# A change to a kernel

A Trainium2 kernel in Tile for eight cores. Each change is traced through the code before it is run; then its result is given, and at the end why.

## The inputs

From the reference program:

~~~python
D_MODEL = 1024
BATCH = 1
SEQ = 512
DEPTH = 2
N_Q_HEADS = 8
N_KV_HEADS = 2
Q_PER_KV = N_Q_HEADS // N_KV_HEADS
HEAD_DIM = 64
WINDOW = 128
ATTN_BLOCK = 128
ATTN_Q_WIDTH = N_Q_HEADS * HEAD_DIM
ATTN_KV_WIDTH = N_KV_HEADS * HEAD_DIM
N_RET_HEADS = 8
RET_KEY_DIM = 32
RET_VAL_DIM = 64
RET_CHUNK = 128
RET_QK_WIDTH = N_RET_HEADS * RET_KEY_DIM
RET_V_WIDTH = N_RET_HEADS * RET_VAL_DIM
D_FF_DENSE = 2816
N_EXPERTS = 8
TOP_K = 2
D_FF_EXPERT = 1408
N_DENSE_LAYERS = (DEPTH + 1) // 2
N_MOE_LAYERS = DEPTH // 2
IN_SIZES = (ATTN_Q_WIDTH, ATTN_KV_WIDTH, ATTN_KV_WIDTH,
            RET_QK_WIDTH, RET_QK_WIDTH, RET_V_WIDTH, RET_V_WIDTH, RET_V_WIDTH,
            2 * D_MODEL)
IN_WIDTH = sum(IN_SIZES)
DEEPNORM_ALPHA = (2 * DEPTH) ** 0.25
DEEPNORM_BETA = (8 * DEPTH) ** -0.25
LN_EPS = 1e-5
GN_EPS = 1e-5
NEG_INF = -1e30
kernel_name = 'hybrid_swa_retention_moe_deepnorm'
~~~

The reference program's inputs, by name, type and shape, before any split over the cores:

~~~text
x: bfloat16 [1, 512, 1024]
ln_emb_g: bfloat16 [1024]
ln_emb_b: bfloat16 [1024]
w_in: bfloat16 [2, 1024, 4864]
b_gate: bfloat16 [2, 2048]
sink_logits: bfloat16 [2, 8]
decay_fwd: bfloat16 [2, 8]
decay_bwd: bfloat16 [2, 8]
w_o_attn: bfloat16 [2, 512, 1024]
w_o_ret: bfloat16 [2, 512, 1024]
w_out: bfloat16 [2, 1024, 1024]
ln1_g: bfloat16 [2, 1024]
ln1_b: bfloat16 [2, 1024]
ffn_w1: bfloat16 [1, 1024, 2816]
ffn_w3: bfloat16 [1, 1024, 2816]
ffn_w2: bfloat16 [1, 2816, 1024]
router_w: bfloat16 [1, 1024, 8]
router_b: bfloat16 [1, 8]
moe_w1: bfloat16 [1, 8, 1024, 1408]
moe_w3: bfloat16 [1, 8, 1024, 1408]
moe_w2: bfloat16 [1, 8, 1408, 1024]
ln2_g: bfloat16 [2, 1024]
ln2_b: bfloat16 [2, 1024]
~~~

## The kernel

This version passes the check below.

~~~python
import math
import ml_dtypes
import numpy as np
from concourse import mybir
import concourse.bass as bass
G8 = [list(range(8))]
A = mybir.AluOpType
F = mybir.ActivationFunctionType
BF = mybir.dt.bfloat16
F32 = mybir.dt.float32
AX = mybir.AxisListType
CORES = ("core_a", "core_b", "hbm")
ALPHA = 4.0 ** 0.25
EPS = 1e-5
def input_shard_spec():
    return {
        "x": (None, CORES, None),
        "sink_logits": (None, CORES),
        "decay_fwd": (None, CORES),
        "decay_bwd": (None, CORES),
        "ffn_w1": (None, None, CORES),
        "ffn_w3": (None, None, CORES),
        "ffn_w2": (None, CORES, None),
        "moe_w1": (None, None, None, CORES),
        "moe_w3": (None, None, None, CORES),
        "moe_w2": (None, None, CORES, None),
    }
def _tables():
    bf = ml_dtypes.bfloat16
    eye = np.eye(128)
    cen = np.zeros((128, 128))
    one64 = np.zeros((128, 128))
    for h in range(2):
        s = slice(64 * h, 64 * h + 64)
        cen[s, s] = np.eye(64) - 1.0 / 64
        one64[s, s] = 1.0 / 64
    onesD = np.full((128, 128), 1.0 / 1024)
    fold = np.zeros((128, 128))
    for p in range(128):
        fold[p, 64 + p % 64] = 1.0
    ahi = np.float32(np.asarray(ALPHA, bf))
    cst = np.concatenate([eye, cen, one64, onesD, fold, ahi * eye, (ALPHA - ahi) * eye], axis=1).astype(bf)
    q = np.arange(128)[:, None]
    kk = np.arange(384)[None, :]
    dist = np.abs(kk - 128 - q)
    ali = np.stack([np.where(dist <= 128, -8.0 * 2.0 ** -(h + 1) * dist, -1e30) for h in range(8)]).astype(bf)
    j = np.arange(128)[:, None]
    u = np.arange(512)[None, :]
    df = u - j
    db = j + 384 - u
    dif = np.concatenate([np.maximum(df, 0), np.maximum(db, 0)], axis=1).astype(np.float16)
    msk = np.concatenate([df >= 0, db > 0], axis=1).astype(bf)
    gsel = np.zeros((128, 1408))
    for e in range(8):
        gsel[e, 176 * e:176 * e + 176] = 1.0
    return cst, ali, dif, msk, gsel.astype(bf)
def kernel(tc, ins, outs):
    nc = tc.nc
    V, S, P, T, SP = nc.vector, nc.scalar, nc.gpsimd, nc.tensor, nc.sync
    out = outs[0]
    pid = nc.partition_id()
    cst_np, ali_np, dif_np, msk_np, gsel_np = _tables()
    cst_d = nc.inline_tensor(cst_np, name="cst_tab")
    ali_d = nc.inline_tensor(ali_np, name="ali_tab")
    dif_d = nc.inline_tensor(dif_np, name="dif_tab")
    gsel_d = nc.inline_tensor(gsel_np[0:8], name="gsel_tab")
    msk_d = nc.inline_tensor(msk_np, name="msk_tab")
    def LD(gate, **kw):
        return after(SP.dma_start(**kw), gate)
    def after(dma, ins_):
        if ins_ is not None:
            tc.add_manual_dep(
                dma.ins, ins_.ins.name,
                mybir.DependencyInfo(mybir.DependencyClass.Sync, mybir.DependencyReason.DATA), reason="load order")
        return dma
    fixed = {"PE": False, "ACT": False}
    last = {}
    def chain(eng, ins_):
        if fixed[eng] and eng in last:
            tc.add_manual_dep(
                ins_.ins, last[eng].ins.name,
                mybir.DependencyInfo(mybir.DependencyClass.NoSync, mybir.DependencyReason.SCHED_ONLY), reason="queue order")
        last[eng] = ins_
        return ins_
    def MM(*a, **kw):
        return chain("PE", T.matmul(*a, **kw))
    def TP(*a):
        return chain("PE", T.transpose(*a))
    def ACT(*a, **kw):
        return chain("ACT", S.activation(*a, **kw))
    def CP(*a):
        return chain("ACT", S.copy(*a))
    def sigmoid(dst, src, tmp, nbias=0.0):
        ACT(tmp, src, F.Exp, bias=nbias, scale=-1.0)
        ACT(tmp, tmp, F.Ln, bias=1.0)
        ACT(dst, tmp, F.Exp, scale=-1.0)
    import contextlib
    with contextlib.ExitStack() as st:
        cp = st.enter_context(tc.sbuf_pool(name="const", bufs=1))
        wp = st.enter_context(tc.sbuf_pool(name="weights", bufs=1))
        ap = st.enter_context(tc.sbuf_pool(name="acts", bufs=1))
        kp = st.enter_context(tc.sbuf_pool(name="work", bufs=1))
        pp = st.enter_context(tc.psum_pool(name="ps", bufs=1))
        def psum(dt=F32, cols=512, tag="b"):
            return pp.tile([128, cols], dt, name=tag, tag=tag, bufs={"b": 5, "g": 2, "z": 1}[tag])
        def hcols(ap, h):
            return ap.rearrange("p (r t) -> p r t", r=8)[:, :, 32 * h:32 * h + 32]
        xin = ap.tile([64, 1024], BF, name="xin")
        SP.dma_start(out=xin[:], in_=ins["x"][0])
        cst = cp.tile([128, 7, 128], BF, name="cst")
        S.dma_start(out=cst[:].rearrange("p a b -> p (a b)"), in_=cst_d[:, :])
        eye, cen, one64, onesD, fold, ahi, alo = [cst[:, i, :] for i in range(7)]
        lnp = cp.tile([128, 10, 8], BF, name="lnp")
        prow = cp.tile([16, 128], BF, name="prow")
        P.dma_start(out=prow[0:8, :], in_=ins["ln_emb_g"].rearrange("(k p) -> k p", k=8))
        P.dma_start(out=prow[8:16, :], in_=ins["ln_emb_b"].rearrange("(k p) -> k p", k=8))
        prow2 = cp.tile([68, 128], BF, name="prow2")
        sc = cp.tile([128, 3, 2], BF, name="sc")
        rbb = cp.tile([64, 8], BF, name="rbb")
        rw = cp.tile([128, 8, 8], BF, name="rw")
        def load_win(l, gate=None):
            w = wp.tile([128, 8, 768], BF, name=f"win{l}")
            src = ins["w_in"][l]
            def sect(a, b, s):
                return src[:, a:b].rearrange("(k p) (s c) -> p k s c", k=8, s=s)
            LD(gate, out=w[:, :, 0:64], in_=src[:, bass.ds(pid * 64, 64)].rearrange("(k p) c -> p k c", k=8))
            s2 = src[:, 768:1280].rearrange("(k p) (s c) -> p k s c", k=8, s=2)
            for s in range(2):
                LD(gate, out=w[:, :, 128 * s + 64:128 * s + 96],
                             in_=src[:, bass.ds(pid * 32 + (768 + 256 * s), 32)].rearrange("(k p) c -> p k c", k=8))
            for s in range(2):
                LD(gate, out=w[:, :, 128 + 128 * s:192 + 128 * s],
                             in_=src[:, bass.ds((pid // 4) * 64 + (512 + 128 * s), 64)].rearrange("(k p) c -> p k c", k=8))
            for s in range(3):
                LD(gate, out=w[:, :, 320 + 64 * s:384 + 64 * s],
                             in_=src[:, bass.ds(pid * 64 + (1280 + 512 * s), 64)].rearrange("(k p) c -> p k c", k=8))
            return w
        def load_wgate(l, w, gate):
            src = ins["w_in"][l]
            for s in range(2):
                LD(gate, out=w[:, :, 512 + 128 * s:640 + 128 * s],
                             in_=src[:, bass.ds(pid * 128 + (2816 + 1024 * s), 128)].rearrange("(k p) c -> p k c", k=8))
        win0 = load_win(0)
        for i, nm in enumerate(("ln1_g", "ln1_b", "ln2_g", "ln2_b")):
            SP.dma_start(out=prow2[16 * i:16 * i + 16, :], in_=ins[nm].rearrange("l (k p) -> (l k) p", k=8))
        SP.dma_start(out=prow2[64:68, :], in_=ins["b_gate"].rearrange("l (s c) -> (l s) c", s=2)[:, bass.ds(pid * 128, 128)])
        for i, nm in enumerate(("sink_logits", "decay_fwd", "decay_bwd")):
            SP.dma_start(out=sc[:, i, :], in_=ins[nm].rearrange("a b -> (a b)").partition_broadcast(128))
        SP.dma_start(out=rbb[:], in_=ins["router_b"].rearrange("a b -> (a b)").partition_broadcast(64))
        SP.dma_start(out=rw[:], in_=ins["router_w"][0].rearrange("(k p) e -> p k e", k=8))
        S.preload_act_table_set("natural_log_exp_and_others")
        def lnexp(gi, bi, eng=V):
            lnx = kp.tile([128, 2, 8, 32], BF, name="lnx", bufs=2)
            eng.tensor_copy(lnx[:, 0, :, :], lnp[:, gi, :].unsqueeze(2).to_broadcast([128, 8, 32]))
            eng.tensor_copy(lnx[:, 1, :, :], lnp[:, bi, :].unsqueeze(2).to_broadcast([128, 8, 32]))
            return lnx
        def ln(zb, lnx, name, res):
            def wt(nm, dt=BF, shape=(128, 8, 32)):
                return kp.tile(list(shape), dt, name=nm, bufs=2)
            xo = ap.tile([128, 8, 32], BF, name=name)
            st1 = psum()
            for k in range(8):
                MM(st1[:, 0:32], lhsT=onesD, rhs=zb[:, k, :], start=(k == 0), stop=(k == 7))
            zc = wt("zc")
            V.tensor_tensor(zc[:], zb[:], st1[:, 0:32].unsqueeze(1).to_broadcast([128, 8, 32]), A.subtract)
            sq = wt("sq")
            V.tensor_tensor(sq[:], zc[:], zc[:], A.mult)
            zg = wt("zg")
            V.tensor_tensor(zg[:], zc[:], lnx[:, 0, :, :], A.mult)
            yield
            st2 = psum()
            for k in range(8):
                MM(st2[:, 0:32], lhsT=onesD, rhs=sq[:, k, :], start=(k == 0), stop=(k == 7))
            lv = wt("lv", F32, (128, 32))
            ACT(lv[:], st2[:, 0:32], F.Ln, bias=EPS)
            rs = wt("rs", BF, (128, 32))
            ACT(rs[:], lv[:], F.Exp, scale=-0.5)
            xn = wt("xn")
            V.tensor_tensor(xn[:], zg[:], rs[:].unsqueeze(1).to_broadcast([128, 8, 32]), A.mult)
            V.tensor_tensor(xo[:], xn[:], lnx[:, 1, :, :], A.add)
            res.append(xo)
        def drain(g):
            for _ in g:
                pass
        def residual(pz, xs):
            for i, a in enumerate((ahi, alo)):
                MM(pz, lhsT=a, rhs=xs[:].rearrange("p k t -> p (k t)"), start=(i == 0), stop=False)
        def warm(n):
            ps = psum()
            for _ in range(n):
                MM(ps[:], lhsT=eye, rhs=cst[:, 0:4, :].rearrange("p a b -> p (a b)"), start=True, stop=True)
        def exchange(dst, src, how, pat):
            with tc.collective(replica_groups=G8, shared_outs=[dst], sems=1) as cc:
                (rv,) = cc.sems
                inc = cc.remote_dma_broadcast_einops(dst, src, remote_sem=rv, **{how: pat})
                trig = cc.last_trigger
                cc.wait_inc(rv, inc, acquire=[dst])
            return trig
        def gather_x(xs, h):
            xt = ap.tile([128, 8, 256], BF, name=f"xT{h}")
            trig = exchange(xt[:], xs[:].rearrange("p k t -> p (k t)"), "repeat", "R p f -> S p R f")
            return xt[:].rearrange("p r (k t) -> p r k t", k=8), trig
        def mixer(l, xT, xs, win, wo, wout, bg, mid=None):
            def proj(ps, cs, h, rows=128):
                for k in range(8):
                    MM(hcols(ps[0:rows, :], h), lhsT=win[:, k, cs], rhs=xh[h][:, :, k, :], start=(k == 0), stop=(k == 7))
            fixed["PE"] = fixed["ACT"] = True
            xh = [xT[0]()]
            pq = [psum(), psum()]
            pg, pgt0 = psum(tag="g"), psum(tag="g")
            GATE = [slice(512, 640), slice(640, 768)]
            for ti in range(2):
                proj(pq[ti], slice(128 * ti, 128 * ti + 96), 0, 96)
            next(bg, None)
            proj(pg, slice(384, 512), 0)
            next(bg, None)
            proj(pgt0, GATE[0], 0)
            drain(bg)
            xh.append(xT[1]())
            qk = []
            for ti in range(2):
                proj(pq[ti], slice(128 * ti, 128 * ti + 96), 1, 96)
                t = ap.tile([96, 512], BF, name=f"qk{ti}")
                (CP if ti else V.tensor_copy)(t[:], pq[ti][0:96, :])
                qk.append(t)
            qT, kT = qk
            proj(pg, slice(384, 512), 1)
            tg = kp.tile([128, 512], F32, name="th", bufs=2)
            sigmoid(tg[:], pg[:], tg[:])
            af, ab, rsc = [], [], []
            for J in range(4):
                ps = psum()
                MM(ps[:], lhsT=kT[64:96, 128 * J:128 * J + 128], rhs=qT[64:96, :], start=True, stop=True)
                rsc.append(ps)
            for J in range(4):
                a = ap.tile([128, 512], BF, name=f"af{J}", tag=f"t{J}")
                V.tensor_tensor(a[:, 128 * J:], rsc[J][:, 128 * J:], dec[l][:, 0:512 - 128 * J], A.mult)
                b = ap.tile([128, 512], BF, name=f"ab{J}", tag=f"t{J + 4}")
                w = 128 * (J + 1)
                V.tensor_tensor(b[:, 0:w], rsc[J][:, 0:w], dec[l][:, 512 + 384 - 128 * J:512 + 384 - 128 * J + w], A.mult)
                af.append(a)
                ab.append(b)
            pv = psum()
            for tt in range(4):
                for k in range(8):
                    for r in range(2):
                        for h in range(2):
                            o = 64 * r + 32 * h
                            MM(pv[o:o + 32, 128 * tt:128 * tt + 128], lhsT=xh[h][:, 2 * tt + r, k, :], rhs=win[:, k, 256:384], start=(k == 0), stop=(k == 7), tile_position=(0, o))
            v = ap.tile([128, 4, 128], BF, name="v")
            CP(v[:].rearrange("p a b -> p (a b)"), pv[:])
            gs = ap.tile([128, 8, 2, 64], BF, name="gs", tag="xin")
            def gate_sig(pgt, gi):
                t = kp.tile([128, 512], F32, name="th", bufs=2)
                sigmoid(gs[:, :, gi, :], pgt[:].rearrange("p (s t) -> p s t", s=8), t[:].rearrange("p (s t) -> p s t", s=8), nbg[:, 2 * l + gi:2 * l + gi + 1])
            proj(pgt0, GATE[0], 1)
            asc = []
            for n in range(4):
                k0, k1 = max(0, n - 1), min(3, n + 1)
                w = 128 * (k1 - k0 + 1)
                ps = psum()
                o = 128 * (k0 - (n - 1))
                MM(ps[:, 0:w], lhsT=eye, rhs=ali[:, o:o + w], start=True, stop=False)
                MM(ps[:, 0:w], lhsT=qT[0:64, 128 * n:128 * n + 128], rhs=kT[0:64, 128 * k0:128 * k0 + w], start=False, stop=True)
                asc.append((ps, k0, w))
            mx = kp.tile([128, 4], F32, name="mx")
            for n in range(4):
                V.reduce_max(mx[:, n:n + 1], asc[n][0][:, 0:asc[n][2]], AX.X)
            nm = kp.tile([128, 4], F32, name="nm")
            V.tensor_scalar(nm[:], mx[:], -0.125, nsk[:, l:l + 1], A.mult, A.min)
            sg = ap.tile([128, 512], BF, name="sg")
            V.tensor_tensor(sg[:], tg[:], pg[:], A.mult)
            gate_sig(pgt0, 0)
            py = psum()
            for i in range(4):
                MM(py[0:64, 128 * i:512], lhsT=v[:, i, 64:128], rhs=af[i][:, 128 * i:512], start=(i == 0), stop=(i == 3))
                J = 3 - i
                MM(py[64:128, 0:128 * (J + 1)], lhsT=v[:, J, 64:128], rhs=ab[J][:, 0:128 * (J + 1)], start=(i == 0), stop=(i == 3))
            yb = kp.tile([128, 512], BF, name="yb")
            sq = kp.tile([128, 512], BF, name="ysq")
            lv = kp.tile([128, 512], F32, name="ylv", tag="th", bufs=2)
            rs = kp.tile([128, 512], BF, name="yrs")
            gsg = kp.tile([128, 512], BF, name="gsg")
            yn = kp.tile([128, 512], BF, name="yn")
            hs = ap.tile([128, 512], BF, name="hs")
            C2 = [slice(0, 256), slice(256, 512)]
            for c in C2:
                CP(yb[:, c], py[:, c])
            pgt1 = psum(tag="g")
            proj(pgt1, GATE[1], 0)
            pc = psum()
            for c in C2:
                MM(pc[:, c], lhsT=cen, rhs=yb[:, c], start=True, stop=True)
            for c in C2:
                ACT(sq[:, c], pc[:, c], F.Square)
            proj(pgt1, GATE[1], 1)
            pvv = psum()
            for c in C2:
                MM(pvv[:, c], lhsT=one64, rhs=sq[:, c], start=True, stop=True)
            den = kp.tile([128, 4], F32, name="den")
            p = kp.tile([128, 4, 384], BF, name="p", tag="p")
            for n in range(4):
                ps, k0, w = asc[n]
                ACT(p[:, n, 0:w], ps[:, 0:w], F.Exp, bias=nm[:, n:n + 1], scale=0.125, accum_out=den[:, n:n + 1])
            es = kp.tile([128, 4], F32, name="es")
            ACT(es[:], nm[:], F.Exp, bias=sk[:, l:l + 1])
            for c in C2:
                ACT(lv[:, c], pvv[:, c], F.Ln, bias=EPS)
                ACT(rs[:, c], lv[:, c], F.Exp, scale=-0.5)
            warm(4)
            dn = kp.tile([128, 4], F32, name="dn")
            V.tensor_tensor(dn[:], den[:], es[:], A.add)
            rd = kp.tile([128, 4], F32, name="rd")
            V.reciprocal(rd[:], dn[:])
            pn = kp.tile([128, 4, 384], BF, name="pn")
            for n in range(4):
                w = asc[n][2]
                V.tensor_scalar(pn[:, n, 0:w], p[:, n, 0:w], rd[:, n:n + 1], None, A.mult)
            pT = []
            for half in range(2):
                pt = psum(BF, 1024)
                c0 = 0
                t = kp.tile([128, 640], BF, name=f"pTs{half}")
                for n in (2 * half, 2 * half + 1):
                    _, k0, w = asc[n]
                    pT.append((t, c0, k0, w // 128))
                    for c in range(w // 128):
                        TP(pt[:, c0:c0 + 128], pn[:, n, 128 * c:128 * c + 128], eye)
                        c0 += 128
                V.tensor_copy(t[:], pt[:, 0:640])
            for c in C2:
                V.tensor_tensor(gsg[:, c], rs[:, c], sg[:, c], A.mult)
                V.tensor_tensor(yn[:, c], pc[:, c], gsg[:, c], A.mult)
            po = psum()
            for n in range(4):
                t, c0, k0, nb = pT[n]
                for c in range(nb):
                    MM(po[0:64, 128 * n:128 * n + 128], lhsT=v[:, k0 + c, 0:64], rhs=t[:, c0 + 128 * c:c0 + 128 * c + 128], start=(c == 0), stop=(c == nb - 1))
            CP(hs[0:64, :], po[0:64, :])
            pf = psum()
            for c in C2:
                MM(pf[:, c], lhsT=fold, rhs=yn[:, c], start=True, stop=True)
                V.tensor_copy(hs[64:128, c], pf[64:128, c])
            hr = ap.tile([128, 8, 64], BF, name="hr")
            exchange(hr[:], hs[:].rearrange("p (s t) -> p s t", s=8), "rearrange", "R p S f -> S p R f")
            gate_sig(pgt1, 1)
            grec = ap.tile([128, 8, 128], BF, name="grec")
            first = exchange(grec[:], gs[:].rearrange("p s g t -> p s (g t)"), "rearrange", "R p S f -> S p R f")
            warm(5)
            if mid is not None:
                mid()
            grv = grec[:].rearrange("p r (g t) -> p r g t", g=2)
            lnx = lnexp(2 + l, 4 + l)
            pz = psum(tag="z")
            zv = pz[:].rearrange("p (d t) -> p d t", d=8)
            for h in range(2):
                for i, a in enumerate((ahi, alo)):
                    MM(zv[:, :, 32 * h:32 * h + 32], lhsT=a, rhs=xs[h][:], start=(h == 0 and i == 0), stop=False)
            mg = [kp.tile([128, 4, 64], BF, name=f"mg{i}") for i in range(2)]
            u1 = kp.tile([128, 8, 64], BF, name="u1")
            u2 = kp.tile([128, 8, 64], BF, name="u2")
            for half in range(2):
                ds = slice(4 * half, 4 * half + 4)
                pa, pr = psum(), psum()
                for d in range(4 * half, 4 * half + 4):
                    cs = slice(64 * (d % 4), 64 * (d % 4) + 64)
                    for i in range(8):
                        MM(pa[:, cs], lhsT=wo[0:64, i, 128 * d:128 * d + 128], rhs=hr[0:64, i, :], start=(i == 0), stop=(i == 7))
                        MM(pr[:, cs], lhsT=wo[64:128, i, 128 * d:128 * d + 128], rhs=hr[64:128, i, :], start=(i == 0), stop=(i == 7))
                V.tensor_tensor(u1[:, ds, :], pa[:, 0:256].rearrange("p (d t) -> p d t", d=4), grv[:, ds, 0, :], A.mult)
                V.tensor_tensor(u2[:, ds, :], pr[:, 0:256].rearrange("p (d t) -> p d t", d=4), grv[:, ds, 1, :], A.mult)
                V.tensor_tensor(mg[half][:], u1[:, ds, :], u2[:, ds, :], A.add)
            for k in range(8):
                for d in range(8):
                    MM(pz[:, 64 * d:64 * d + 64], lhsT=wout[:, k, 128 * d:128 * d + 128], rhs=mg[k // 4][:, k % 4, :], start=False, stop=(k == 7 and d == 7))
            def tail(h):
                zb = kp.tile([128, 8, 32], BF, name="zb", bufs=2)
                (CP if h == 0 else V.tensor_copy)(zb[:], zv[:, :, 32 * h:32 * h + 32])
                yield
                yield from ln(zb, lnx, f"xm{h}", xo)
            xo = []
            t0, t1 = tail(0), tail(1)
            next(t0)
            next(t1)
            warm(2)
            next(t0)
            next(t1)
            warm(3)
            drain(t0)
            xT0 = gather_x(xo[0], 0)
            drain(t1)
            xT1 = gather_x(xo[1], 1)
            warm(5)
            return xo, [xT0[0], xT1[0]], first, xT1[1]
        def ffn(up, n, rows, w2, xs, gi, bi, fill, sent):
            lnx = lnexp(gi, bi)
            xo = []
            def down(h, hid, bg):
                yrs = []
                for q in range(2):
                    ys = ap.tile([128, 8, 4, 32], BF, name=f"ys{q}")
                    g = 4 if n < 4 else 2
                    for d0 in range(0, 4, g):
                        pss = [psum() for _ in range(g)]
                        for part in ((0, n - 1), (n - 1, n)):
                            for i in range(g):
                                d = 4 * q + d0 + i
                                for k in range(*part):
                                    r = rows(k)
                                    MM(pss[i][:, 0:256], lhsT=w2[0:r, k, 128 * d:128 * d + 128], rhs=hid[k][0:r, :], start=(k == 0), stop=(k == n - 1))
                        for i in range(g):
                            (CP if i % 2 else V.tensor_copy)(ys[:, :, d0 + i, :], pss[i][:, 0:256].rearrange("p (s t) -> p s t", s=8))
                        next(bg, None)
                    yr = ap.tile([128, 8, 128], BF, name=f"yr{q}")
                    sent(h, q, exchange(yr[:], ys[:].rearrange("p s d t -> p s (d t)"), "rearrange", "R p S f -> S p R f"))
                    yrs.append(yr)
                return yrs
            def finish(h, yrs, last_half):
                pz = psum(tag="z")
                residual(pz[:, 0:256], xs[h])
                for q in range(2):
                    for r in range(8):
                        MM(pz[:, 128 * q:128 * q + 128], lhsT=eye, rhs=yrs[q][:, r, :], start=False, stop=(q == 1 and r == 7))
                zb = kp.tile([128, 8, 32], BF, name="zb", bufs=2)
                CP(zb[:].rearrange("p d t -> p (d t)"), pz[:, 0:256])
                yield
                yield from ln(zb, lnx, f"xa{h}", xo)
                yield from fill(h, xo[h])
            fixed["PE"] = fixed["ACT"] = True
            none = iter(())
            hid = [up(0, none), None]
            head = up(1, none, start=True)
            y0 = down(0, hid[0], none)
            bg = finish(0, y0, False)
            hid[1] = up(1, bg, head=head)
            y1 = down(1, hid[1], bg)
            drain(bg)
            return xo, finish(1, y1, True)
        def glu(ps, r, name, extra=None):
            pa, pb = ps[0:r, 0:256], ps[0:r, 256:512]
            t = kp.tile([128, 256], F32, name="tu", bufs=2)
            sigmoid(t[0:r, :], pa, t[0:r, :])
            u = kp.tile([128, 256], BF, name="glu_u", bufs=2)
            V.tensor_tensor(u[0:r, :], t[0:r, :], pa, A.mult)
            h = ap.tile([128, 256], BF, name=name, tag=f"t{name[3:]}" if name[:3] == "h0_" else name)
            if extra is None:
                V.tensor_tensor(h[0:r, :], u[0:r, :], pb, A.mult)
            else:
                u2 = kp.tile([128, 256], BF, name="glu_v", bufs=2)
                V.tensor_tensor(u2[0:r, :], u[0:r, :], pb, A.mult)
                V.tensor_tensor(h[0:r, :], u2[0:r, :], extra, A.mult)
            return h
        def upper(xT, w1, w3, n, rows, lead, gate=None):
            def mm(ps, h, j, w):
                r = rows(j)
                for k in range(8):
                    MM(ps[0:r, 256 * w:256 * w + 256], lhsT=(w1, w3)[w][:, k, 128 * j:128 * j + r], rhs=xT[h][:, :, k, :], start=(k == 0), stop=(k == 7))
            def act(ps, h, j):
                ex = None
                if gate is not None:
                    pG = psum()
                    gate(pG, h, j)
                    ex = pG[:, 0:256]
                return glu(ps, rows(j), f"h{h}_{j}", ex)
            def up(h, bg, start=False, head=None):
                if start:
                    ps = psum()
                    mm(ps, h, 0, 0)
                    mm(ps, h, 0, 1)
                    return ps
                lag = 0 if gate is None else (2 if h == 0 else 1)
                out_, wait = [], []
                for j in range(n):
                    if j == 0 and head is not None:
                        ps = head
                    else:
                        ps = psum()
                        mm(ps, h, j, 0)
                        if j > lead:
                            next(bg, None)
                        mm(ps, h, j, 1)
                    if j >= lead:
                        next(bg, None)
                    wait.append((ps, h, j))
                    if len(wait) > lag:
                        out_.append(act(*wait.pop(0)))
                while wait:
                    out_.append(act(*wait.pop(0)))
                return out_
            return up
        def wo_tiles():
            big = wp.tile([128, 16, 1024], BF, name="wob", tag="wob")
            return big[:, 0:8, :], big[:, 8:16, :]
        def load_wo(l, gate, wo, wout, parts=(0, 1, 2, 3)):
            for i, nm in enumerate(("w_o_attn", "w_o_ret")):
                if i in parts:
                    LD(gate, out=wo[64 * i:64 * i + 64, :, :], in_=ins[nm][l].rearrange("(h p) n -> p h n", p=64))
            for i in range(2):
                if 2 + i in parts:
                    LD(gate, out=wout[:, 4 * i:4 * i + 4, :], in_=ins["w_out"][l, 512 * i:512 * i + 512, :].rearrange("(k p) n -> p k n", p=128))
        pp1 = psum(BF, 1024)
        TP(pp1[:, 0:16], prow[:], eye[0:16, 0:16])
        V.tensor_copy(lnp[:, 0:2, :].rearrange("p a k -> p (a k)"), pp1[:, 0:16])
        pe = psum(BF, 1024)
        for k in range(8):
            TP(pe[:, 64 * k:64 * k + 64], xin[:, 128 * k:128 * k + 128], eye[0:64, 0:64])
        lnx0 = lnexp(0, 1, P)
        xs, lns = [], []
        for h in range(2):
            z0 = kp.tile([128, 8, 32], BF, name="zb", bufs=2)
            (CP if h else V.tensor_copy)(z0[:], pe[:, 0:512].rearrange("p (k t) -> p k t", k=8)[:, :, 32 * h:32 * h + 32])
            lns.append(ln(z0, lnx0, f"xa{h}", xs))
        next(lns[0])
        next(lns[1])
        drain(lns[0])
        xT0, ge = gather_x(xs[0], 0)
        dif = wp.tile([128, 1024], mybir.dt.float16, name="dif", tag="f1")
        LD(ge, out=dif[:], in_=dif_d[:, :])
        msk = wp.tile([128, 1024], BF, name="msk", tag="f3")
        LD(ge, out=msk[:], in_=msk_d[:, :])
        ali = cp.tile([128, 384], BF, name="ali")
        LD(ge, out=ali[:], in_=ali_d[bass.ds(pid, 1), :, :].rearrange("a q k -> (a q) k"))
        drain(lns[1])
        xT1, g0 = gather_x(xs[1], 1)
        warm(6)
        load_wgate(0, win0, g0)
        pp2 = psum(BF, 1024)
        TP(pp2[:, 0:68], prow2[:], eye[0:68, 0:68])
        V.tensor_copy(lnp[:, 2:10, :].rearrange("p a k -> p (a k)"), pp2[:, 0:64])
        nbg = cp.tile([128, 4], F32, name="nbg")
        V.tensor_scalar(nbg[:], pp2[:, 64:68], -1.0, None, A.mult)
        sk = cp.tile([128, 2], F32, name="sk")
        V.tensor_copy(sk[:], sc[:, 0, :])
        nsk = cp.tile([128, 2], F32, name="nsk")
        V.tensor_scalar(nsk[:], sc[:, 0, :], -1.0, None, A.mult)
        rb = cp.tile([64, 8], F32, name="rb")
        V.tensor_copy(rb[:], rbb[:])
        dv = cp.tile([128, 4], F32, name="dv")
        V.tensor_copy(dv[:], sc[:, 1:3, :].rearrange("p a b -> p (a b)"))
        nd = cp.tile([128, 4], F32, name="nd")
        V.tensor_scalar(nd[:], dv[:], -1.0, None, A.mult)
        na = cp.tile([128, 4], F32, name="na")
        V.tensor_tensor(na[:], dv[:], nd[:], A.min)
        en = cp.tile([128, 4], F32, name="en")
        ACT(en[:], na[:], F.Exp)
        l1 = cp.tile([128, 4], F32, name="l1")
        ACT(l1[:], en[:], F.Ln, bias=1.0)
        mn = cp.tile([128, 4], F32, name="mn")
        V.tensor_scalar(mn[:], dv[:], 0.0, None, A.min)
        lg = cp.tile([128, 4], F32, name="lg")
        V.tensor_tensor(lg[:], mn[:], l1[:], A.subtract)
        dec = []
        wo, wout = wo_tiles()
        load_wo(0, g0, wo, wout)
        lnc = cp.tile([128, 1], F32, name="lnc")
        V.memset(lnc[:], -0.5 * math.log(32.0))
        def make_dec(l):
            d = cp.tile([128, 1024], BF, name=f"dec{l}")
            for dr in range(2):
                cs = slice(512 * dr, 512 * dr + 512)
                e = kp.tile([128, 512], BF, name="dtmp", tag="yb")
                ACT(e[:], dif[:, cs], F.Exp, bias=lnc[:], scale=lg[:, 2 * dr + l:2 * dr + l + 1])
                V.tensor_tensor(d[:, cs], e[:], msk[:, cs], A.mult)
            dec.append(d)
        make_dec(0)
        xs, xT, gh, g1 = mixer(0, [lambda: xT0, lambda: xT1], xs, win0, wo, wout, iter(()), lambda: make_dec(1))
        f1 = wp.tile([128, 8, 352], BF, name="f1")
        LD(gh, out=f1[:], in_=ins["ffn_w1"][0].rearrange("(k p) n -> p k n", k=8))
        f3 = wp.tile([128, 8, 352], BF, name="f3")
        LD(gh, out=f3[:], in_=ins["ffn_w3"][0].rearrange("(k p) n -> p k n", k=8))
        f2 = wp.tile([128, 3, 1024], BF, name="f2")
        LD(gh, out=f2[:, 0:2, :], in_=ins["ffn_w2"][0, 0:256, :].rearrange("(k p) n -> p k n", p=128))
        LD(gh, out=f2[0:96, 2, :], in_=ins["ffn_w2"][0, 256:352, :])
        m13 = wp.tile([128, 2, 8, 1408], BF, name="m13", tag="m1w")
        def load_m13(e, gate):
            for w in range(2):
                LD(gate, out=m13[:, w, :, 176 * e:176 * e + 176], in_=ins[f"moe_w{2 * w + 1}"][0, e].rearrange("(k p) n -> p k n", k=8))
        win1 = load_win(1, g1)
        wo1, wout1 = wo_tiles()
        load_wo(1, g1, wo1, wout1, (0,))
        def frows(j):
            return 128 if j < 2 else 96
        nxt = {}
        def fill0(h, x):
            nxt[h] = gather_x(x, h)
            yield
        def sent0(h, q, trig):
            if (h, q) == (0, 1):
                load_wgate(1, win1, trig)
                load_wo(1, trig, wo1, wout1, (1,))
        xs, rest = ffn(upper(xT, f1, f3, 3, frows, 1), 3, frows, f2, xs, 6, 8, fill0, sent0)
        def second():
            g2 = nxt[1][1]
            load_wo(1, g2, wo1, wout1, (2, 3))
            load_m13(0, g2)
            load_m13(1, g2)
            return nxt[1][0]
        xs, xT, gh, g3 = mixer(1, [lambda: nxt[0][0], second], xs, win1, wo1, wout1, rest)
        gsel = kp.tile([8, 1408], BF, name="gsel", tag="p")
        LD(gh, out=gsel[:], in_=gsel_d[:, :])
        load_m13(2, gh)
        load_m13(3, gh)
        pl = psum()
        for h in range(2):
            for k in range(8):
                MM(pl[32 * h:32 * h + 32, 0:8], lhsT=xs[h][:, k, :], rhs=rw[:, k, :], start=(k == 0), stop=(k == 7), tile_position=(0, 32 * h))
        lo = kp.tile([64, 8], F32, name="lo")
        V.tensor_tensor(lo[:], pl[0:64, 0:8], rb[:], A.add)
        m8 = kp.tile([64, 8], F32, name="m8")
        V.max(m8[:], lo[:])
        nm1 = kp.tile([64, 1], F32, name="nm1")
        V.tensor_scalar(nm1[:], m8[:, 0:1], -1.0, None, A.mult)
        e2 = kp.tile([64, 1], F32, name="e2")
        ACT(e2[:], m8[:, 1:2], F.Exp, bias=nm1[:])
        ee = kp.tile([64, 8], F32, name="ee")
        ACT(ee[:], lo[:], F.Exp, bias=nm1[:])
        den = kp.tile([64, 1], F32, name="den2")
        V.tensor_scalar(den[:], e2[:], 1.0, None, A.add)
        rd = kp.tile([64, 1], F32, name="rd2")
        V.reciprocal(rd[:], den[:])
        sel = kp.tile([64, 8], F32, name="sel")
        V.tensor_scalar(sel[:], lo[:], m8[:, 1:2], rd[:], A.is_ge, A.mult)
        gt = kp.tile([64, 8], BF, name="gt")
        V.tensor_tensor(gt[:], sel[:], ee[:], A.mult)
        gall = ap.tile([8, 8, 64], BF, name="gall")
        pt = psum(BF, 1024)
        TP(pt[0:8, 0:64], gt[:], eye[0:64, 0:64])
        gT = kp.tile([8, 64], BF, name="gT")
        V.tensor_copy(gT[:], pt[0:8, 0:64])
        g3 = exchange(gall[:], gT[:], "repeat", "R p f -> S p R f")
        def gate(pG, h, j):
            MM(pG[:, 0:256], lhsT=gsel[:, 128 * j:128 * j + 128], rhs=gall[:, :, 32 * h:32 * h + 32], start=True, stop=True)
        for e in range(4, 8):
            load_m13(e, g3)
        m2w = wp.tile([128, 11, 1024], BF, name="m2w", tag="wob")
        src = ins["moe_w2"][0].rearrange("e f n -> (e f) n").rearrange("(k p) n -> p k n", p=128)
        for k in range(0, 11, 2):
            LD(g3, out=m2w[:, k:min(k + 2, 11), :], in_=src[:, k:min(k + 2, 11), :])
        def fill1(h, x):
            yield from output(h, x)
        oalls = []
        def output(h, x):
            if not oalls:
                while not nxt.get("up_done"):
                    yield
                oalls.append(wp.tile([32, 2, 8, 1024], BF, name="oall", tag="m1w"))
            po = psum(BF, 1024)
            for k in range(8):
                TP(po[0:32, 128 * k:128 * k + 128], x[:, k, :], eye)
            xo = ap.tile([32, 1024], BF, name=f"xo{h}")
            CP(xo[:, 0:512], po[0:32, 0:512])
            V.tensor_copy(xo[:, 512:1024], po[0:32, 512:1024])
            yield
            dst = oalls[0][:, h, :, :]
            exchange(dst, xo[:], "repeat", "R p f -> S p R f")
            SP.dma_start(out=out[0].rearrange("(r h t) n -> h t r n", h=2, t=32)[h], in_=dst)
        def sent1(h, q, trig):
            pass
        mup = upper(xT, m13[:, 0, :, :], m13[:, 1, :, :], 11, lambda j: 128, 2, gate)
        def up1(h, bg, **kw):
            r = mup(h, bg, **kw)
            if h == 1 and "head" in kw:
                nxt["up_done"] = True
            return r
        xs, rest = ffn(up1, 11, lambda k: 128, m2w, xs, 7, 9, fill1, sent1)
        drain(rest)
~~~

## The check

Each version is built for the chip and then run in the instruction-level simulator with its race detector on. The run must end, and the outputs must be finite and agree with the reference within bounds. A version can fail by a data race, a semaphore race, a deadlock, NaN or inf, wrong values, a read of memory that it has not written, or a refusal by the build. The simulator fills memory that was never written with NaN and refuses most reads of bytes that still belong to an earlier tile. Tile gives a tile its slot at its first write; tiles of one tag take their slots in the order in which the code first writes them, while other ready work may be reordered; a deadlock over slots is found when the kernel is built.

## Change 1, to the kernel above

~~~diff
--- before.py
+++ after.py
@@ -39,7 +39,7 @@
     for p in range(128):
         fold[p, 64 + p % 64] = 1.0
     ahi = np.float32(np.asarray(ALPHA, bf))
-    cst = np.concatenate([eye, cen, one64, onesD, fold, ahi * eye, (ALPHA - ahi) * eye], axis=1).astype(bf)
+    cst = np.concatenate([eye, onesD, cen, one64, fold, ahi * eye, (ALPHA - ahi) * eye], axis=1).astype(bf)
     q = np.arange(128)[:, None]
     kk = np.arange(384)[None, :]
     dist = np.abs(kk - 128 - q)
@@ -63,7 +63,7 @@
     cst_d = nc.inline_tensor(cst_np, name="cst_tab")
     ali_d = nc.inline_tensor(ali_np, name="ali_tab")
     dif_d = nc.inline_tensor(dif_np, name="dif_tab")
-    gsel_d = nc.inline_tensor(gsel_np[0:8], name="gsel_tab")
+    gsel_d = nc.inline_tensor(gsel_np, name="gsel_tab")
     msk_d = nc.inline_tensor(msk_np, name="msk_tab")
     def LD(gate, **kw):
         return after(SP.dma_start(**kw), gate)
@@ -73,7 +73,7 @@
                 dma.ins, ins_.ins.name,
                 mybir.DependencyInfo(mybir.DependencyClass.Sync, mybir.DependencyReason.DATA), reason="load order")
         return dma
-    fixed = {"PE": False, "ACT": False}
+    fixed = {"PE": False, "ACT": False, "V": False}
     last = {}
     def chain(eng, ins_):
         if fixed[eng] and eng in last:
@@ -90,6 +90,8 @@
         return chain("ACT", S.activation(*a, **kw))
     def CP(*a):
         return chain("ACT", S.copy(*a))
+    def TT(*a):
+        return chain("V", V.tensor_tensor(*a))
     def sigmoid(dst, src, tmp, nbias=0.0):
         ACT(tmp, src, F.Exp, bias=nbias, scale=-1.0)
         ACT(tmp, tmp, F.Ln, bias=1.0)
@@ -108,8 +110,9 @@
         xin = ap.tile([64, 1024], BF, name="xin")
         SP.dma_start(out=xin[:], in_=ins["x"][0])
         cst = cp.tile([128, 7, 128], BF, name="cst")
-        S.dma_start(out=cst[:].rearrange("p a b -> p (a b)"), in_=cst_d[:, :])
-        eye, cen, one64, onesD, fold, ahi, alo = [cst[:, i, :] for i in range(7)]
+        S.dma_start(out=cst[:, 0:2, :].rearrange("p a b -> p (a b)"), in_=cst_d[:, 0:256])
+        S.dma_start(out=cst[:, 2:7, :].rearrange("p a b -> p (a b)"), in_=cst_d[:, 256:896])
+        eye, onesD, cen, one64, fold, ahi, alo = [cst[:, i, :] for i in range(7)]
         lnp = cp.tile([128, 10, 8], BF, name="lnp")
         prow = cp.tile([16, 128], BF, name="prow")
         P.dma_start(out=prow[0:8, :], in_=ins["ln_emb_g"].rearrange("(k p) -> k p", k=8))
@@ -118,7 +121,7 @@
         sc = cp.tile([128, 3, 2], BF, name="sc")
         rbb = cp.tile([64, 8], BF, name="rbb")
         rw = cp.tile([128, 8, 8], BF, name="rw")
-        def load_win(l, gate=None):
+        def load_win(l, gate=None, late=False):
             w = wp.tile([128, 8, 768], BF, name=f"win{l}")
             src = ins["w_in"][l]
             def sect(a, b, s):
@@ -131,23 +134,30 @@
             for s in range(2):
                 LD(gate, out=w[:, :, 128 + 128 * s:192 + 128 * s],
                              in_=src[:, bass.ds((pid // 4) * 64 + (512 + 128 * s), 64)].rearrange("(k p) c -> p k c", k=8))
-            for s in range(3):
+            load_wret(l, w, gate, range(1 if late else 3))
+            return w
+        def load_wret(l, w, gate, parts):
+            src = ins["w_in"][l]
+            for s in parts:
                 LD(gate, out=w[:, :, 320 + 64 * s:384 + 64 * s],
                              in_=src[:, bass.ds(pid * 64 + (1280 + 512 * s), 64)].rearrange("(k p) c -> p k c", k=8))
-            return w
         def load_wgate(l, w, gate):
             src = ins["w_in"][l]
             for s in range(2):
                 LD(gate, out=w[:, :, 512 + 128 * s:640 + 128 * s],
                              in_=src[:, bass.ds(pid * 128 + (2816 + 1024 * s), 128)].rearrange("(k p) c -> p k c", k=8))
-        win0 = load_win(0)
+        win0 = load_win(0, late=True)
+        dif = wp.tile([128, 1024], mybir.dt.float16, name="dif", tag="f1")
+        SP.dma_start(out=dif[:], in_=dif_d[:, :])
+        msk = wp.tile([128, 1024], BF, name="msk", tag="f3")
+        SP.dma_start(out=msk[:], in_=msk_d[:, :])
+        ali = cp.tile([128, 384], BF, name="ali")
+        SP.dma_start(out=ali[:], in_=ali_d[bass.ds(pid, 1), :, :].rearrange("a q k -> (a q) k"))
         for i, nm in enumerate(("ln1_g", "ln1_b", "ln2_g", "ln2_b")):
             SP.dma_start(out=prow2[16 * i:16 * i + 16, :], in_=ins[nm].rearrange("l (k p) -> (l k) p", k=8))
         SP.dma_start(out=prow2[64:68, :], in_=ins["b_gate"].rearrange("l (s c) -> (l s) c", s=2)[:, bass.ds(pid * 128, 128)])
         for i, nm in enumerate(("sink_logits", "decay_fwd", "decay_bwd")):
             SP.dma_start(out=sc[:, i, :], in_=ins[nm].rearrange("a b -> (a b)").partition_broadcast(128))
-        SP.dma_start(out=rbb[:], in_=ins["router_b"].rearrange("a b -> (a b)").partition_broadcast(64))
-        SP.dma_start(out=rw[:], in_=ins["router_w"][0].rearrange("(k p) e -> p k e", k=8))
         S.preload_act_table_set("natural_log_exp_and_others")
         def lnexp(gi, bi, eng=V):
             lnx = kp.tile([128, 2, 8, 32], BF, name="lnx", bufs=2)
@@ -162,11 +172,11 @@
             for k in range(8):
                 MM(st1[:, 0:32], lhsT=onesD, rhs=zb[:, k, :], start=(k == 0), stop=(k == 7))
             zc = wt("zc")
-            V.tensor_tensor(zc[:], zb[:], st1[:, 0:32].unsqueeze(1).to_broadcast([128, 8, 32]), A.subtract)
+            TT(zc[:], zb[:], st1[:, 0:32].unsqueeze(1).to_broadcast([128, 8, 32]), A.subtract)
             sq = wt("sq")
-            V.tensor_tensor(sq[:], zc[:], zc[:], A.mult)
+            TT(sq[:], zc[:], zc[:], A.mult)
             zg = wt("zg")
-            V.tensor_tensor(zg[:], zc[:], lnx[:, 0, :, :], A.mult)
+            TT(zg[:], zc[:], lnx[:, 0, :, :], A.mult)
             yield
             st2 = psum()
             for k in range(8):
@@ -176,8 +186,8 @@
             rs = wt("rs", BF, (128, 32))
             ACT(rs[:], lv[:], F.Exp, scale=-0.5)
             xn = wt("xn")
-            V.tensor_tensor(xn[:], zg[:], rs[:].unsqueeze(1).to_broadcast([128, 8, 32]), A.mult)
-            V.tensor_tensor(xo[:], xn[:], lnx[:, 1, :, :], A.add)
+            TT(xn[:], zg[:], rs[:].unsqueeze(1).to_broadcast([128, 8, 32]), A.mult)
+            TT(xo[:], xn[:], lnx[:, 1, :, :], A.add)
             res.append(xo)
         def drain(g):
             for _ in g:
@@ -212,9 +222,12 @@
             for ti in range(2):
                 proj(pq[ti], slice(128 * ti, 128 * ti + 96), 0, 96)
             next(bg, None)
-            proj(pg, slice(384, 512), 0)
-            next(bg, None)
-            proj(pgt0, GATE[0], 0)
+            if l:
+                proj(pg, slice(384, 512), 0)
+                next(bg, None)
+                proj(pgt0, GATE[0], 0)
+            else:
+                warm(4)
             drain(bg)
             xh.append(xT[1]())
             qk = []
@@ -224,9 +237,6 @@
                 (CP if ti else V.tensor_copy)(t[:], pq[ti][0:96, :])
                 qk.append(t)
             qT, kT = qk
-            proj(pg, slice(384, 512), 1)
-            tg = kp.tile([128, 512], F32, name="th", bufs=2)
-            sigmoid(tg[:], pg[:], tg[:])
             af, ab, rsc = [], [], []
             for J in range(4):
                 ps = psum()
@@ -253,7 +263,16 @@
             def gate_sig(pgt, gi):
                 t = kp.tile([128, 512], F32, name="th", bufs=2)
                 sigmoid(gs[:, :, gi, :], pgt[:].rearrange("p (s t) -> p s t", s=8), t[:].rearrange("p (s t) -> p s t", s=8), nbg[:, 2 * l + gi:2 * l + gi + 1])
-            proj(pgt0, GATE[0], 1)
+            for h in range(l, 2):
+                proj(pg, slice(384, 512), h)
+            tg = kp.tile([128, 512], F32, name="th", bufs=2)
+            if l:
+                sigmoid(tg[:], pg[:], tg[:])
+            py = psum()
+            for i in range(4):
+                MM(py[0:64, 128 * i:512], lhsT=v[:, i, 64:128], rhs=af[i][:, 128 * i:512], start=(i == 0), stop=(i == 3))
+                J = 3 - i
+                MM(py[64:128, 0:128 * (J + 1)], lhsT=v[:, J, 64:128], rhs=ab[J][:, 0:128 * (J + 1)], start=(i == 0), stop=(i == 3))
             asc = []
             for n in range(4):
                 k0, k1 = max(0, n - 1), min(3, n + 1)
@@ -269,13 +288,6 @@
             nm = kp.tile([128, 4], F32, name="nm")
             V.tensor_scalar(nm[:], mx[:], -0.125, nsk[:, l:l + 1], A.mult, A.min)
             sg = ap.tile([128, 512], BF, name="sg")
-            V.tensor_tensor(sg[:], tg[:], pg[:], A.mult)
-            gate_sig(pgt0, 0)
-            py = psum()
-            for i in range(4):
-                MM(py[0:64, 128 * i:512], lhsT=v[:, i, 64:128], rhs=af[i][:, 128 * i:512], start=(i == 0), stop=(i == 3))
-                J = 3 - i
-                MM(py[64:128, 0:128 * (J + 1)], lhsT=v[:, J, 64:128], rhs=ab[J][:, 0:128 * (J + 1)], start=(i == 0), stop=(i == 3))
             yb = kp.tile([128, 512], BF, name="yb")
             sq = kp.tile([128, 512], BF, name="ysq")
             lv = kp.tile([128, 512], F32, name="ylv", tag="th", bufs=2)
@@ -286,14 +298,15 @@
             C2 = [slice(0, 256), slice(256, 512)]
             for c in C2:
                 CP(yb[:, c], py[:, c])
-            pgt1 = psum(tag="g")
-            proj(pgt1, GATE[1], 0)
             pc = psum()
             for c in C2:
                 MM(pc[:, c], lhsT=cen, rhs=yb[:, c], start=True, stop=True)
             for c in C2:
                 ACT(sq[:, c], pc[:, c], F.Square)
-            proj(pgt1, GATE[1], 1)
+            if not l:
+                sigmoid(tg[:], pg[:], tg[:])
+            V.tensor_tensor(sg[:], tg[:], pg[:], A.mult)
+            proj(pgt0, GATE[0], l)
             pvv = psum()
             for c in C2:
                 MM(pvv[:, c], lhsT=one64, rhs=sq[:, c], start=True, stop=True)
@@ -307,7 +320,12 @@
             for c in C2:
                 ACT(lv[:, c], pvv[:, c], F.Ln, bias=EPS)
                 ACT(rs[:, c], lv[:, c], F.Exp, scale=-0.5)
-            warm(4)
+            if not l:
+                proj(pgt0, GATE[0], 1)
+            gate_sig(pgt0, 0)
+            pgt1 = psum(tag="g")
+            for h in range(2):
+                proj(pgt1, GATE[1], h)
             dn = kp.tile([128, 4], F32, name="dn")
             V.tensor_tensor(dn[:], den[:], es[:], A.add)
             rd = kp.tile([128, 4], F32, name="rd")
@@ -379,6 +397,7 @@
                 yield
                 yield from ln(zb, lnx, f"xm{h}", xo)
             xo = []
+            fixed["V"] = True
             t0, t1 = tail(0), tail(1)
             next(t0)
             next(t1)
@@ -390,7 +409,8 @@
             xT0 = gather_x(xo[0], 0)
             drain(t1)
             xT1 = gather_x(xo[1], 1)
-            warm(5)
+            fixed["V"] = False
+            warm(8)
             return xo, [xT0[0], xT1[0]], first, xT1[1]
         def ffn(up, n, rows, w2, xs, gi, bi, fill, sent):
             lnx = lnexp(gi, bi)
@@ -399,7 +419,7 @@
                 yrs = []
                 for q in range(2):
                     ys = ap.tile([128, 8, 4, 32], BF, name=f"ys{q}")
-                    g = 4 if n < 4 else 2
+                    g = 4 if n < 4 and h == 1 and q == 0 else 2
                     for d0 in range(0, 4, g):
                         pss = [psum() for _ in range(g)]
                         for part in ((0, n - 1), (n - 1, n)):
@@ -416,6 +436,8 @@
                     yrs.append(yr)
                 return yrs
             def finish(h, yrs, last_half):
+                if last_half and n > 4:
+                    warm(5)
                 pz = psum(tag="z")
                 residual(pz[:, 0:256], xs[h])
                 for q in range(2):
@@ -479,11 +501,13 @@
                         if j > lead:
                             next(bg, None)
                         mm(ps, h, j, 1)
-                    if j >= lead:
+                    wait.append((ps, h, j))
+                    if j > lead:
                         next(bg, None)
-                    wait.append((ps, h, j))
                     if len(wait) > lag:
                         out_.append(act(*wait.pop(0)))
+                    if j == lead:
+                        next(bg, None)
                 while wait:
                     out_.append(act(*wait.pop(0)))
                 return out_
@@ -514,16 +538,13 @@
         next(lns[1])
         drain(lns[0])
         xT0, ge = gather_x(xs[0], 0)
-        dif = wp.tile([128, 1024], mybir.dt.float16, name="dif", tag="f1")
-        LD(ge, out=dif[:], in_=dif_d[:, :])
-        msk = wp.tile([128, 1024], BF, name="msk", tag="f3")
-        LD(ge, out=msk[:], in_=msk_d[:, :])
-        ali = cp.tile([128, 384], BF, name="ali")
-        LD(ge, out=ali[:], in_=ali_d[bass.ds(pid, 1), :, :].rearrange("a q k -> (a q) k"))
+        load_wret(0, win0, ge, (1, 2))
         drain(lns[1])
         xT1, g0 = gather_x(xs[1], 1)
         warm(6)
         load_wgate(0, win0, g0)
+        LD(g0, out=rbb[:], in_=ins["router_b"].rearrange("a b -> (a b)").partition_broadcast(64))
+        LD(g0, out=rw[:], in_=ins["router_w"][0].rearrange("(k p) e -> p k e", k=8))
         pp2 = psum(BF, 1024)
         TP(pp2[:, 0:68], prow2[:], eye[0:68, 0:68])
         V.tensor_copy(lnp[:, 2:10, :].rearrange("p a k -> p (a k)"), pp2[:, 0:64])
@@ -596,7 +617,7 @@
             load_m13(1, g2)
             return nxt[1][0]
         xs, xT, gh, g3 = mixer(1, [lambda: nxt[0][0], second], xs, win1, wo1, wout1, rest)
-        gsel = kp.tile([8, 1408], BF, name="gsel", tag="p")
+        gsel = kp.tile([128, 1408], BF, name="gsel", tag="p")
         LD(gh, out=gsel[:], in_=gsel_d[:, :])
         load_m13(2, gh)
         load_m13(3, gh)
@@ -604,6 +625,7 @@
         for h in range(2):
             for k in range(8):
                 MM(pl[32 * h:32 * h + 32, 0:8], lhsT=xs[h][:, k, :], rhs=rw[:, k, :], start=(k == 0), stop=(k == 7), tile_position=(0, 32 * h))
+        warm(4)
         lo = kp.tile([64, 8], F32, name="lo")
         V.tensor_tensor(lo[:], pl[0:64, 0:8], rb[:], A.add)
         m8 = kp.tile([64, 8], F32, name="m8")
@@ -622,12 +644,13 @@
         V.tensor_scalar(sel[:], lo[:], m8[:, 1:2], rd[:], A.is_ge, A.mult)
         gt = kp.tile([64, 8], BF, name="gt")
         V.tensor_tensor(gt[:], sel[:], ee[:], A.mult)
-        gall = ap.tile([8, 8, 64], BF, name="gall")
+        gall = ap.tile([128, 8, 64], BF, name="gall")
+        V.memset(gall[:], 0.0)
         pt = psum(BF, 1024)
         TP(pt[0:8, 0:64], gt[:], eye[0:64, 0:64])
         gT = kp.tile([8, 64], BF, name="gT")
         V.tensor_copy(gT[:], pt[0:8, 0:64])
-        g3 = exchange(gall[:], gT[:], "repeat", "R p f -> S p R f")
+        g3 = exchange(gall[0:8, :, :], gT[:], "repeat", "R p f -> S p R f")
         def gate(pG, h, j):
             MM(pG[:, 0:256], lhsT=gsel[:, 128 * j:128 * j + 128], rhs=gall[:, :, 32 * h:32 * h + 32], start=True, stop=True)
         for e in range(4, 8):
~~~

### Trace

**Step 1. Hunks in order.**
- `cst` column order; index unpacking; the load becomes two ACT-queue DMAs.
- `gsel_d` has 128 rows; `gsel` becomes `[128, 1408]` (tag "p").
- `fixed["V"]` and `TT` chain the five `tensor_tensor` of `ln`, active only in the mixer tail.
- `load_win(late)`/`load_wret`: columns 384:512 of `win0` arrive later.
- `dif`, `msk`, `ali` load earlier; `rbb`, `rw` later.
- Mixer: `pg`, `pgt0`, `pgt1`, `py`, the `tg` sigmoid and `gate_sig(pgt0, 0)` move (tags "g", "b", "th"); `warm` calls change.
- FFN: group size `g`, a `warm(5)` in `finish`, and the place of `next(bg)` in `up`.
- `gall` becomes 128 partitions with a memset; the exchange goes to `gall[0:8]`.

**Step 2. Constants.** The concatenation is eye, onesD, cen, one64, fold, ahi, alo. The unpacking is `eye, onesD, cen, one64, fold, ahi, alo`. The two DMAs cover slots 0:2 (columns 0:256) and 2:7 (256:896): 2·128 = 256 and 5·128 = 640, together 896. `warm` reads `cst[:, 0:4, :]`, written by both DMAs, and Tile tracks both. Names and bytes agree.

**Step 3. `win0` columns.** Does any matmul read 384:512 before it is written? `range(1 if late else 3)` leaves s = 0, columns 320:384. `load_wret(0, win0, ge, (1, 2))` writes 384:448 and 448:512, and is written in the code before `mixer(0, ...)`. The first reader is `proj(pg, slice(384, 512), h)` inside that mixer; `pv` reads 256:384, already loaded. `win1` is loaded with `late` False, so it has all three parts. `load_wret` is defined before the call `load_win(0, late=True)`. Every column has a writer.

**Step 4. Moved loads.** `dif` (tag "f1") and `msk` (tag "f3") are still the first tiles of their tags; `f1` and `f3` are written after `make_dec(1)`, the last reader. `rbb` is written by `LD(g0, ...)` ahead of `V.tensor_copy(rb[:], rbb[:])`; `rw` is read only after mixer 1. No read precedes its write in the code, so Tile sees each as a true dependence.

**Step 5. Tag "b", five slots, in mixer 0.** PE is chained, so first writes follow this list: pq0, pq1, warm, rsc0, rsc1, then rsc2 and rsc3 in the slots that the `qk` copies and warm give back. `pv` takes the remaining slot. `py` now comes before `asc`: it needs a slot of an rsc, free after the two multiplications of that J. asc0 to asc3 then need the other rsc slots and `pv`'s, which `CP(v...)` releases.

Live now: py and asc0–3, five. `pc` needs `py`'s slot, released by `CP(yb[:, c], py[:, c])`, which stands ahead of it and needs no later matmul. Live: pc and asc0–3, again five. Does `pvv` close a cycle? It needs an asc slot, released by `ACT(p[:, n, 0:w], ps[:, 0:w], F.Exp...)`. On the ACT chain that stands after Square (needs `pc`) and, in layer 0, after the `tg` sigmoid (needs `pg`), but before `lv`, which is the first ACT to read `pvv`. Its bias `nm` comes from `reduce_max` over asc. So Exp never waits on `pvv`, and PE only stalls.

**Step 6. Tag "g", two slots.** First writes: layer 0 pg, pgt0, pgt1; layer 1 the same. `pgt1` needs `pg` released by `V.tensor_tensor(sg[:], tg[:], pg[:], A.mult)`. That waits on the `tg` sigmoid, whose inputs are earlier on PE and ACT. `proj(pgt0, GATE[0], l)` gives half 0 in layer 0 and half 1 in layer 1; `if not l: proj(pgt0, GATE[0], 1)` adds the other half, and layer 1 did half 0 near the top. `range(l, 2)` does likewise for `pg`. Each half is a complete k loop before the other half starts; the Trainium skill's PSUM page says `first_mm` clears bits across the bank but not data, so the finished half survives. All 512 columns are written before `gate_sig(pgt0, 0)`.

**Step 7. Tag "th", two slots.** Order of first writes is now tg, lv, t for gate 0, t for gate 1. t for gate 0 needs `tg` free, which the `sg` multiplication gives; t for gate 1 needs `lv`, read by `rs` ahead of it on ACT. Layer 1's `tg` follows layer 0's gate 0. No later ACT is needed to release an earlier one.

**Step 8. The V chain.** With `fixed["V"]` True the order is zc0, sq0, zg0, zc1, sq1, zg1, xn0, xo0, xn1, xo1. PE order is st1_0, st1_1, warm, st2_0, st2_1; ACT order is lv0, rs0, lv1, rs1. xn0 waits on rs0, which needs st2_0 and sq0, all before it. zc1 needs st1_1, before st2_0. The three orders agree. The first chained link goes back to an older `TT`, already issued. Work buffers with `bufs=2` hold both halves.

**Step 9. FFN.** For n = 3, h = 0, g = 2: pairs of `pss` plus the live `head` make five at most with two pairs. With h = 1, q = 0, g = 4 there is no head left. All `d0` from 0 to 3 are covered either way. In `up`, n = 3, lead 1, j = 1 now runs `act` and then one `next`; j = 2 runs two, so three as before. For n = 11, h = 1, lag 1: at j = 2 act(1) runs, then `finish` begins; at j = 3 st1, then st2, before act(2). Live in "b": ps2, ps3, st2, pG, at most five with st1. lv0 of `ln` is put on ACT before act(2)'s sigmoid and needs nothing from it; zc, which frees st1, needs zb, queued earlier. `warm(5)` in the last `finish` takes one "b" tile that frees itself.

**Step 10. `gall` and `gsel`.** The gate now contracts over 128 partitions. Are rows 8–127 finite? `V.memset(gall[:], 0.0)` writes them, and `gsel_np` has zeros there because only e < 8 is set. The tag "p" slot: p takes 4·384·2 = 3072 bytes, gsel 2816. Partition counts do not change the per-partition bytes, since fewer partitions still reserve all.

Can a peer's write to `gall[0:8]` land before this core's memset and be wiped? The exchange declares `shared_outs=[dst]` over the same tile, overlapping the memset. The same declaration must protect `oall`, which takes over `m13`'s slot, so a ready signal is expected to follow local accesses to the destination; its code is not printed. The memset is written before the exchange, so it is one of those accesses. The matmul follows both the memset and `cc.wait_inc(rv, inc, acquire=[dst])`. Destination `[8, 8, 64]` matches eight copies of `[8, 64]`.

**Step 11. Weighing.** No slot cycle, missing writer or mixed column turned up. The riskiest new access is the memset of `gall` against remote writes, closed by `shared_outs=[dst]` so far as printed lines go; next is `pvv` waiting for an asc slot, closed by Exp preceding `lv` on ACT. The forecast is a pass, with the remainder on a race at `gall` or a slot deadlock.

Verdict before the run: it passes the check (chance of passing: 85 in 100).

### Result

The version passed the check.

## Why change 1 passed

A near version read memory that it had not written, or went out of bounds:

~~~text
concourse.bass_interp.WorkerFailure: Worker process crashed during simulation: 1 (exit code 1), 2 (exit code 1), 3 (exit code 1), 4 (exit code 1), 5 (exit code 1), 6 (exit code 1), 7 (exit code 1), 8 (exit code 1)
Worker 1 raised RuntimeError: Attempt to read data for psum tensor g_300 (id: 12) accessed memory that's partially uninitialized
(The other workers' errors are in this exception's `raised`, and on stderr.)
~~~

From that version to this one:

~~~diff
--- before.py
+++ after.py
@@ -321,7 +321,7 @@
                 ACT(lv[:, c], pvv[:, c], F.Ln, bias=EPS)
                 ACT(rs[:, c], lv[:, c], F.Exp, scale=-0.5)
-            gate_sig(pgt0, 0)
             if not l:
                 proj(pgt0, GATE[0], 1)
+            gate_sig(pgt0, 0)
             pgt1 = psum(tag="g")
             for h in range(2):
~~~

The weak place is layer 0's first gate. The change moves layer 0's two writes of `pgt0`: `proj(pgt0, GATE[0], l)`, which for l = 0 writes only half 0, and later `if not l: proj(pgt0, GATE[0], 1)`. Through `hcols` each half covers 32 of every 64 columns, so 256 of 512. `gate_sig(pgt0, 0)` reads `pgt[:]`, all 512 columns. It now stands after the second call, so Tile orders its first Exp behind both halves.

The near version had `gate_sig(pgt0, 0)` ahead of that call. In layer 0 the Exp then read 256 columns that no matmul had written into this tile. The message, "Attempt to read data for psum tensor g_300 ... partially uninitialized", fits: tag "g" and a partial write. The message names no instruction, but layer 0's `pgt0` is the only tile of tag "g" whose read the differing line puts ahead of one of its writes, so g_300 is that tile. Layer 1 is whole either way, with half 0 written near its top and half 1 by the l = 1 call.

The deciding rule comes from the check's text and the message: a read of unwritten bytes by an instruction such as this Exp is refused. Tile keeps program order between write and read and cannot supply a write that the code places later. In the original kernel `proj(pgt0, GATE[0], 1)` already stood before `gate_sig(pgt0, 0)`.

The trace in hindsight. The forecast was right. Step 6 decided it: it took the halves of `pgt0` for each layer and closed on "All 512 columns are written before `gate_sig(pgt0, 0)`", exactly the order the near version broke. Step 11, however, ranked `gall` and `pvv` as riskiest instead. Step 3's "Every column has a writer" is too wide: no load writes columns 96:128 and 224:256 of `win0`, which is harmless because no matmul reads them. Step 10 rested on code that is not printed, the ready signal behind `shared_outs=[dst]`. The pass settles, for the build and the simulator, that the memset of `gall` did not race with the peers' pushes and that no slot deadlock arose over `pvv`; neither order on a chip was run.

To carry over. When a change splits the writes of one PSUM tile into calls chosen by layer, list for each layer which columns are written before the first full-width read, and check that the read stands after the last of those calls.
